# A change to a kernel

A Trainium2 kernel in raw Bass. Each change is traced through the code before it is run; then its result is given, and at the end why.

## The inputs

From the reference program:

~~~python
D_MODEL = 1024
BATCH = 1
SEQ = 512
DEPTH = 2
N_MIXERS = 2
N_META = 16
N_S5_LAYERS = (DEPTH + N_MIXERS - 1) // N_MIXERS
N_ATTN_LAYERS = DEPTH // N_MIXERS
S5_GROUP = 16
S5_GROUPS = D_MODEL // S5_GROUP
S5_STATE = 64
DT_MIN = 1e-3
DT_MAX = 1e-1
DA_HEADS = 8
DA_HEAD_DIM = D_MODEL // DA_HEADS // 2
DA_V_DIM = 2 * DA_HEAD_DIM
ROPE_THETA = 10000.0
Q_BLOCK = 128
D_FF = 256 * ((int(8 * D_MODEL / 3) + 255) // 256)
CONV_WIDTH = 3
EPS = 1e-6
kernel_name = "hybrid_s5_diffattn_convffn"
~~~

The reference program's inputs, by name, type and shape:

~~~text
x: float32 [1, 512, 1024]
meta_tokens: float32 [16, 1024]
norm_mix_gain: float32 [2, 1024]
norm_ffn_gain: float32 [2, 1024]
s5_a_re: float32 [1, 64, 64]
s5_a_im: float32 [1, 64, 64]
s5_log_dt: float32 [1, 64]
s5_b_re: float32 [1, 64, 64, 16]
s5_b_im: float32 [1, 64, 64, 16]
s5_c_re: float32 [1, 64, 16, 64]
s5_c_im: float32 [1, 64, 16, 64]
s5_d: float32 [1, 1024]
s5_w_glu: float32 [1, 1024, 2048]
s5_b_glu: float32 [1, 2048]
attn_w_qkv: float32 [1, 1024, 3072]
attn_lambda: float32 [1, 4, 64]
attn_subln_gain: float32 [1, 128]
attn_w_o: float32 [1, 1024, 1024]
ffn_w_up: float32 [2, 1024, 5632]
ffn_conv_w: float32 [2, 3, 5632]
ffn_conv_b: float32 [2, 5632]
ffn_w_down: float32 [2, 2816, 1024]
final_norm_gain: float32 [1024]
~~~

## The kernel

This version passes the check below. Parts that the changes do not touch are left out, as marked.

~~~python
import math
from contextlib import ExitStack
import numpy as np
import concourse.bass as bass
from concourse import mybir
F32 = mybir.dt.float32
F32R = mybir.dt.float32r
ACT = mybir.ActivationFunctionType
ALU = mybir.AluOpType
AX = mybir.AxisListType
P = 128
D = 1024
CT = D // P
META = 16
SEQ = 512
L = META + SEQ
# ... lines 17 to 21 left out
NK = L // T
BG = P // GC
HEADS, HD = 8, 64
# ... lines 25 to 27 left out
U_GLU, U_UP0, U_DN0, U_QKV, U_WO, U_UP1, U_DN1, U_END = 0, 16, 60, 84, 108, 116, 160, 184
ALL = ((0, 264), (264, 264))
FROM12 = ((12, 258), (270, 258))
FROM16 = ((16, 256), (272, 256))
TILES = ((0, META),) + tuple((META + P * i, P) for i in range(SEQ // P))
NT = len(TILES)
NQ = NT - 1
NS = HEADS * NQ
# ... lines 36 to 43 left out
FREE = 1
def shape_constants():
# ... lines 46 to 54 left out
    inv = (10000.0 ** (-np.arange(half, dtype=np.float32) / np.float32(half))).astype(np.float32)
    ang = (np.arange(L, dtype=np.float32)[None, :] * inv[:, None]).astype(np.float32)
# ... lines 57 to 61 left out
        self.eng, self.sem, self.base, self.k = eng, sem, 0, 0
# ... lines 63 to 72 left out
def build(nc, inp, out):
# ... lines 74 to 76 left out
    with ctx:
        def sem(name):
            return ctx.enter_context(nc.semaphore(name))
# ... lines 80 to 86 left out
        hT = at("hT", [P, CT, L], F32)
        O_HG = top[0]
        hgH = at("hgH", [P, CT, L], F32R)
        hgL = at("hgL", [P, CT, L], F32R)
        O_ACTH = top[0]
        actH = at("actH", [P, FT, L], F32R)
        O_ACTL = top[0]
        actL = at("actL", [P, FT, L], F32R)
# ... lines 95 to 103 left out
        rstd = at("rstd", [P, L], F32)
        acc = at("acc", [P, L], F32)
        sqt = at("sqt", [P, L], F32)
        u = at("u", [P, 2, L + 2], F32)
        cg = at("cg", [P, L], F32)
        cv = at("cv", [P, L], F32)
        vstage = at("vstage", [P, 4, P], F32)
        tiny = at("tiny", [P, 640], F32)
        O_SPARE = top[0]
        cs = at("cs", [P, 2, L], F32, offset=O_SPARE)
        fgain = at("fgain", [P, D], F32, offset=O_SPARE)
        qk = at("qk", [P, 4, L], F32, offset=O_ACTH)
        qk0 = at("qk0", [P, 2 * HEADS, META], F32, offset=O_ACTH + 4 * L)
        O_VTOK = O_ACTH + 4 * L + 2 * HEADS * META
        vtok = at("vtok", [P, NT, D], F32, offset=O_VTOK)
        O_OT = O_VTOK + NT * D
        oH = at("oH", [P, CT, L], F32R, offset=O_OT)
        oL = at("oL", [P, CT, L], F32R, offset=O_OT + CT * L)
        o_att = [O_OT + 2 * CT * L]
        def att(name, shape, dt=F32):
# ... lines 124 to 126 left out
            assert o_att[0] <= O_ACTL + FT * L
            return t
        Pb = att("Pb", [P, 2, L])
        Ab = att("Ab", [P, L])
        AT = att("AT", [P, NT, P])
        Ob = att("Ob", [P, 2, NQ, P])
        On = att("On", [P, NQ, P])
        S0 = att("S0", [META, 2, HEADS, META])
        P0 = att("P0", [META, 2, HEADS, META])
        A0 = att("A0", [META, HEADS, META])
        AT0 = att("AT0", [META, HEADS, META])
        O0 = att("O0", [META, HEADS, P])
        ON0 = att("ON0", [META, HEADS, P])
        f0 = att("f0", [META, 128])
# ... lines 141 to 147 left out
        ident, swap64, swap32, mask = (cst[:, i * P:(i + 1) * P] for i in range(4))
        sgn, nsgn = cst[:, 512:513], cst[:, 513:514]
        ps = ctx.enter_context(nc.psum_tensor("ps", [P, 8, 512], F32))
        def pspan(slot, spans):
            return ps[:, 2 * slot:2 * slot + 2, 0:spans[0][1]]
        def span(ap, spans):
            t0, w = spans[0]
            return ap[:, t0:t0 + 2 * w].rearrange("p (a b) -> p a b", a=2)
# ... lines 156 to 162 left out
            b0, b1 = score_base(i)
            return ps_row[:, b0:2 * b1 - b0].rearrange("p (c k) -> p c k", c=2)[:, :, 0:sum(TILES[i + 1])]
        def probs_at(i):
            return ps[:, 3, 0:(i + 1) * P], (ps[0:META, 3, 256:384], ps[0:META, 3, 256:384],
                                             ps[0:META, 3, 384:512], ps[0:META, 2, 128:256])[i]
        def out_at(i):
            return ps[:, 3, 384:512] if i < 2 else ps[:, 2, 0:P]
        def turned(h):
# ... lines 171 to 177 stand in the diff
        w_lo = sem("w_lo")
        w_used = sem("w_used")
        glu_w = inp["s5_w_glu"]
        qkv_w, wo_w = inp["attn_w_qkv"], inp["attn_w_o"]
        up_w, down_w = inp["ffn_w_up"], inp["ffn_w_down"]
        def cols(mat, c0, r0=0, nk=8):
            return mat[r0:r0 + nk * P, ds(c0, P)].rearrange("(k p) c -> p k c", p=P)
        def load_unit(sp, n, src, slot, nk=8):
            if not isinstance(n, int) or n >= 2:
# ... lines 187 to 193 left out
        def split_lo(pool, n, slot, nk=8):
            pool.wait_ge(w_hi, n + 1)
            nc.gpsimd.tensor_tensor(wL[:, slot, 0:nk], raw[:, slot % 2, 0:nk], wH[:, slot, 0:nk].bitcast(F32),
                                    ALU.subtract).then_inc(w_lo, 1)
        def unit_products(pe, n, slot, bank, xH, xL, spans, kt0, nk, first, last, ready=None):
            pe.wait_ge(w_hi, n + 1)
            pe.wait_ge(w_lo, n + 1)
            for k in range(nk):
# ... lines 202 to 204 left out
                for w, x, s0, s1 in ((wH, xH, True, False), (wH, xL, False, False), (wL, xH, False, True)):
                    for b, (t0, tw) in enumerate(spans):
                        mm = nc.tensor.matmul(ps[:, bank + b, 0:tw], w[:, slot, k, :], x[:, kt, t0:t0 + tw],
                                              start=first and k == 0 and s0,
# ... lines 209 to 219 left out
        regions = [[O_HG, O_ACTH], [O_ACTH + CT * L, O_ACTL], [O_ACTL + CT * L, O_ACTL + FT * L],
                   [O_WH + 2048, O_WH + 4096], [O_WL + 2048, O_WL + 4096], [O_SPARE, END],
                   [O_SCR + 128, O_SCR + 128 + 3 * L + 2 * (L + 2) + 2 * L - 8]]
# ... lines 223 to 277 left out
        inv = tiny[:, 16:24].rearrange("p (i c) -> p i c", c=2)
# ... lines 279 to 296 left out
        dve_seq = sem("dve_seq")
# ... lines 298 to 348 left out
        ta_set = sem("ta_set")
        tb_set = sem("tb_set")
        pw_set = sem("pw_set")
        pr_set = sem("pr_set")
        powers = sem("powers")
        cs_in = sem("cs_in")
        lam_in = sem("lam_in")
        fgain_in = sem("fgain_in")
# ... lines 357 to 362 stand in the diff
        v_set = sem("v_set")
        mask_set = sem("mask_set")
        head_in = sem("head_in")
        first = sem("first")
        sc_ps = sem("sc_ps")
        row_ps = sem("row_ps")
        max_set = sem("max_set")
        probs_set = sem("probs_set")
# ... lines 371 to 373 left out
        o_ps = sem("o_ps")
        o_set = sem("o_set")
        o_sq = sem("o_sq")
# ... lines 377 to 398 left out
        def input_powers(V, link, F, b, t):
# ... lines 400 to 405 left out
            V.tensor_tensor(F[:, :], F[:, :], t, ALU.add).then_inc(f_set, 1)
        block = ctx.enter_context(nc.Block())
        def ffn_loads(sp, l):
            nu, nd = (U_UP0, U_DN0) if l == 0 else (U_UP1, U_DN1)
            with sp.Fori(0, FT // 2) as i:
                for c in range(4):
                    load_unit(sp, i * 4 + (nu + c), cols(up_w[l], i * (2 * P) + ((c % 2) * FF + (c // 2) * P)), c)
            with sp.Fori(0, 2) as i:
# ... lines 414 to 418 left out
        def _(sp):
# ... lines 420 to 447 left out
            with sp.Fori(0, 2) as i:
# ... lines 449 to 457 left out
            sp.dma_start(cs[:, :].rearrange("p a t -> p (a t)"), consts[:, 514:514 + 2 * L]).then_inc(cs_in, 16)
            for n in range(3 * HEADS):
                load_unit(sp, U_QKV + n, cols(qkv_w[0], (n % 3) * D + (n // 3) * P), n % 4)
            with sp.Fori(0, 2) as i:
# ... lines 462 to 469 left out
        def _(pe):
# ... lines 471 to 475 left out
            for i, (src, n) in enumerate(((an[:, 0].rearrange("g a n -> g (a n)"), P),
# ... lines 477 to 479 left out
                mm = nc.tensor.transpose(ps[0:n, 1, i * G:(i + 1) * G], src, ident[0:G, 0:G])
            mm.then_inc(pro_ps, 1)
            pe.wait_ge(s_bn, 32)
            for c in range(GC):
                mm = nc.tensor.transpose(ps[:, 2 + c // 8, (c % 8) * G:(c % 8 + 1) * G],
                                         Bn[:, :, :].rearrange("g a n -> g (a n)")[:, c:2 * D:GC], ident[0:G, 0:G])
            mm.then_inc(pro_ps, 1)
            pe.wait_ge(s_cn, 32)
            for t in range(CT):
                mm = nc.tensor.transpose(ps[:, 4 + t // 4, (t % 4) * P:(t % 4 + 1) * P],
                                         Cn[:, t].rearrange("p a n -> p (a n)"), ident)
            mm.then_inc(pro_ps, 1)
            pe.wait_ge(s_vec, 16 * 8)
            for t, rows in enumerate((P, P, 96, 49)):
                mm = nc.tensor.transpose(ps[:, 0, t * P:t * P + rows], vstage[0:rows, t], ident[0:rows, 0:rows])
# ... lines 495 to 503 left out
            def x_transposes(b, par):
# ... lines 505 to 507 left out
                elif b == 0:
                    pe.wait_ge(pro_act, 3)
                for j in range(T):
                    mm = nc.tensor.transpose(ps[:, j // 4, (j % 4) * NK:(j % 4 + 1) * NK],
                                             xb[:, par, j], ident[0:NK, 0:NK])
# ... lines 513 to 515 left out
            def u_transposes(b, par):
# ... lines 517 to 521 left out
                for g in range(BG):
                    mm = nc.tensor.transpose(ps[:, 4 + g // 4, (g % 4) * NK:(g % 4 + 1) * NK],
                                             xn[:, g].rearrange("k j c -> k (j c)"), ident[0:NK, 0:NK])
                mm.then_inc(u_ps, 1)
                pe.wait_ge(f_set, b + 1)
                for g in range(BG):
                    mm = nc.tensor.transpose(ps[:, 2 + g // 4, (g % 4) * P:(g % 4 + 1) * P],
                                             F[:, g].rearrange("p j c -> p (j c)"), ident)
# ... lines 530 to 564 left out
            def z_transposes(b):
                pe.wait_ge(gelu_set, b + 1)
                for j in range(T):
                    mm = nc.tensor.transpose(ps[:, j // 4, (j % 4) * NK:(j % 4 + 1) * NK],
                                             Z2[:, j], ident[0:NK, 0:NK])
# ... lines 570 to 587 left out
            with pe.Fori(0, 2) as i:
# ... lines 589 to 606 left out
            def glu():
                with pe.Fori(0, 4) as i:
                    for q in range(2):
                        pe.wait_ge(glu_free, i * 2 + q + FREE)
                        for c in range(2):
                            unit_products(pe, i * 4 + 2 * q + c, 2 * q + c, (4, 0)[q] + 2 * c, actH, actL, ALL,
                                          0, 8, True, True, z_ready if c == 0 and q == 0 else None)
            def ffn(l, spans, spans_down):
# ... lines 615 to 629 left out
                with pe.Fori(0, FT // 2 - 1) as i:
# ... lines 631 to 633 left out
                with pe.Fori(0, 2) as i:
# ... lines 635 to 646 left out
                        y_transposes(i * 4, i * 4 + 4, 3)
            def y_transposes(ct, n, m):
                pe.wait_ge(h_new[3], n + FREE)
                free = n - 2 if m else ct
                pe.wait_ge(y_set, free + FREE)
                pe.wait_ge(y_sqs, free * 4 + FREE)
                for t in range(SEQ // P):
                    mm = nc.tensor.transpose(ps[:, m % 2, t * P:(t + 1) * P],
# ... lines 655 to 672 stand in the diff
                        pe.wait_ge(hg_lo[1], k + 1)
                    for w, x, s0, s1 in ((wH, hgH, True, False), (wH, hgL, False, False), (wL, hgH, False, True)):
                        for b, (t0, tw) in enumerate(ALL):
                            mm = nc.tensor.matmul(ps[:, unit_bank(n) + b, 0:tw], w[:, n % 4, k, :], x[:, k, t0:t0 + tw],
                                                  start=k == 0 and s0, stop=k == 7 and s1)
                if k1 == 8:
                    mm.then_inc(w_used, 1)
            def v_transposes(h):
                pe.wait_ge(v_norm, h + 1 + FREE)
                bank = unit_bank(3 * h + 2)
                for t, (t0, tn) in enumerate(TILES):
                    o = ps[0:tn, bank + 1, 0:P] if t == 0 else ps[:, bank, (t - 1) * P:t * P]
                    mm = nc.tensor.transpose(o, vt[:, t0:t0 + tn], ident)
                mm.then_inc(v_turned, 1)
            def scores(n):
# ... lines 688 to 692 left out
                if i == 0:
                    pe.wait_ge(qk_set, 2 * h + 3 + FREE)
                if i == NQ - 1 and h >= 2:
                    pe.wait_ge(o_lo, h - 1 + FREE)
                q, k = qk[:, h % 2], qk[:, 2 + h % 2]
# ... lines 698 to 714 left out
            def turn_head(h):
                pe.wait_ge(on_set, h + 1)
                pe.wait_ge(o_lo, h + FREE)
                if h >= HEADS - 2:
                    pe.wait_ge(probs_set, NS)
                for t in range(NQ):
                    mm = nc.tensor.transpose(turned(h)[:, t * P:(t + 1) * P], On[:, t], ident)
                mm.then_inc(ot_ps, 1)
            def first_scores():
                pe.wait_ge(qk_set, 2 * HEADS + 1 + FREE)
                for h in range(HEADS):
                    for c in range(2):
                        half = slice(HD * c, HD * c + HD)
                        o = ps[0:META, 4 + c, h * META:(h + 1) * META]
                        nc.tensor.matmul(o, qk0[half, h], qk0[half, HEADS + h], start=True, stop=False)
                        mm = nc.tensor.matmul(o, identB[:, 0:META], maskB[:, 0:META], start=False, stop=True)
                mm.then_inc(first, 1)
            def first_turned():
                pe.wait_ge(first, 4)
                for h in range(HEADS):
                    mm = nc.tensor.transpose(ps[0:META, 5, h * META:(h + 1) * META], A0[:, h],
                                             ident[0:META, 0:META])
                mm.then_inc(first, 1)
            def first_output():
                pe.wait_ge(first, 6)
                for h in range(HEADS):
                    mm = nc.tensor.matmul(ps[0:META, 6 + h // 4, (h % 4) * P:(h % 4 + 1) * P], AT0[:, h],
                                          vtok[0:META, 0, h * P:(h + 1) * P], start=True, stop=True)
                mm.then_inc(first, 1)
            def first_back():
                pe.wait_ge(first, 10)
                for h in range(HEADS):
                    mm = nc.tensor.transpose(ps[:, 7, h * META:(h + 1) * META], ON0[:, h], ident[0:META, 0:META])
                mm.then_inc(first, 1)
            def attend(h, i):
                n = h * NQ + i
                q_next, k_next, v_next = 3 * (h + 2), 3 * (h + 1) + 1, 3 * (h + 1) + 2
# ... lines 752 to 757 stand in the diff
                    o = probs_at(i)[1] if t == 0 else probs_at(i)[0][:, (t - 1) * P:t * P]
                    mm = nc.tensor.transpose(o, Ab[:, k0:k0 + kn], ident)
                mm.then_inc(pt_ps, 1)
                if n + 2 < NS:
                    scores(n + 2)
                if i == 0 and h >= 2:
                    turn_head(h - 2)
                if n == NS - 2:
                    turn_head(HEADS - 2)
                if i == 0 and more:
                    unit_part(k_next, 0, 4)
                elif i == 1 and more:
                    unit_part(v_next, 0, 3)
                elif i == 2 and more:
                    unit_part(v_next, 5, 7)
                elif i == 3 and more_q:
                    unit_part(q_next, 1, 5)
                if n == NS - NQ:
                    first_turned()
                if n == NS - NQ + 2:
                    first_back()
                if i == 0:
                    pe.wait_ge(v_set, h + 1 + FREE)
                pe.wait_ge(at_set, n + 1)
                for t in (*range(1, i + 2), 0):
                    kn = TILES[t][1]
                    mm = nc.tensor.matmul(out_at(i), AT[0:kn, t, :], vtok[0:kn, t, h * P:(h + 1) * P],
                                          start=t == 1, stop=t == 0)
                mm.then_inc(o_ps, 1)
                if i == 0 and more:
                    unit_part(k_next, 4, 8)
                elif i == 1 and more:
                    unit_part(v_next, 3, 5)
                elif i == 2 and more:
                    unit_part(v_next, 7, 8)
                    if more_q:
                        unit_part(q_next, 0, 1)
                elif i == 3 and more:
                    v_transposes(h + 1)
                    if more_q:
                        unit_part(q_next, 5, 8)
                if n == NS - NQ - 2:
                    first_scores()
                if n == NS - NQ:
                    first_output()
            def qkv_attention():
                unit_part(0, 0, 8)
# ... lines 805 to 816 stand in the diff
                def ready(kt):
                    if kt == 0:
                        pe.wait_ge(first, 13)
                    if kt == HEADS - 1:
                        turn_head(HEADS - 1)
                    pe.wait_ge(o_hi, kt + 1)
                    pe.wait_ge(o_lo, kt + 1 + FREE)
                for n in range(CT):
                    if n >= 4:
                        pe.wait_ge(h_new[2], n - 3 + FREE)
                    unit_products(pe, U_WO + n, n % 4, 2 * ((n + 2) % 4), oH, oL, ALL, 0, 8, True, True,
# ... lines 828 to 830 left out
            ffn(0, ALL, ALL)
# ... lines 832 to 835 left out
        def _(act):
            for s in (v_set, y_sqs):
# ... lines 838 to 954 left out
            with act.Fori(0, 2) as i:
# ... lines 956 to 964 left out
            def glu():
# ... lines 966 to 968 left out
                with act.Fori(0, 4) as i:
                    for q in range(2):
# ... lines 971 to 975 left out
                        nc.scalar.activation(span(cg, ALL), gate, ACT.Sigmoid,
                                             bias=PV[:, ds(i * 2 + (B_GLU + 8 + q), 1)]).then_inc(glu_sig, 1)
                        round_hg(0, i * 2 + q, i * 2 + (GAIN_FFN + q), (0, i * 2 + (q + 1)))
            def root(i):
                act.wait_ge(stat_ps[i], 1)
                nc.scalar.activation(span(sqt, ALL), ps[:, STAT[i]:STAT[i] + 2, 0:264], ACT.Sqrt, bias=eps_col,
                                     scale=1.0 / D).then_inc(stat_sqrt[i], 1)
            def ffn(l, spans, t0):
                nu, nd = (U_UP0, U_DN0) if l == 0 else (U_UP1, U_DN1)
                root(2 * l)
                with act.Fori(0, FT // 2) as i:
                    for q in range(2):
# ... lines 988 to 990 left out
                        nc.scalar.activation(cg[:, t0:], cg[:, t0:], ACT.Silu).then_inc(silu_set[l], 1)
                        act.wait_ge(act_set[l], i * 2 + (q + 1))
                        nc.scalar.activation(actH[:, ds(i * 2 + q, 1), t0:], cg[:, t0:].unsqueeze(1),
                                             ACT.Copy).then_inc(act_hi[l], 1)
                if l == 0:
                    with act.Fori(0, 2) as i:
# ... lines 997 to 1011 left out
            def out_squares(n):
                act.wait_ge(y_set, n + 1 + FREE)
                for t in range(SEQ // P):
                    if n + t:
                        act.wait_ge(y_sqs, 4 * n + t + FREE)
                    ins = nc.scalar.activation(ysq[:, :], ps[:, n % 2, t * P:(t + 1) * P], ACT.Square,
                                               accum_out=ysum[:, 4 * n + t:4 * n + t + 1])
                    ins.then_inc(y_sqs, 1)
# ... lines 1020 to 1029 stand in the diff
                split_hi(act, U_QKV + n + 4, n % 4, (U_QKV + n + 4) // 2)
            def v_out(h):
                act.wait_ge(v_turned, h + 1 + FREE)
                b = unit_bank(3 * h + 2)
                o = slice(h * P, (h + 1) * P)
                nc.scalar.activation(vtok[:, 1:NT, o], ps[:, b].rearrange("p (t c) -> p t c", c=P), ACT.Copy)
                nc.scalar.activation(vtok[0:META, 0:1, o], ps[0:META, b + 1:b + 2, 0:P], ACT.Copy).then_inc(v_set, 1)
            def exponentials(n):
                i = n % NQ
                act.wait_ge(max_set, n + 1)
                nk = sum(TILES[i + 1])
                for c in range(2):
                    ins = nc.scalar.activation(Pb[:, c, 0:nk], score_row(i, c), ACT.Exp, bias=nm[:, c:c + 1],
                                               scale=SCALE, accum_out=esum[:, c:c + 1])
                ins.then_inc(probs_set, 1)
            def attend(h, i):
                n = h * NQ + i
                more = h + 1 < HEADS
                if i < 2 and more:
                    rope_swap(3 * (h + 1) + i)
# ... lines 1050 to 1061 stand in the diff
                if n == NS - NQ + 1:
                    act.wait_ge(first, 8)
                    nc.scalar.activation(rt0, sq0, ACT.Sqrt, bias=eps_col[0:META], scale=1.0 / P).then_inc(first, 1)
                if n == NS - NQ + 2:
                    act.wait_ge(first, 11)
                    nc.scalar.activation(oH[:, :, 0:META], first_row, ACT.Copy, scale=sub_gain).then_inc(first, 1)
                act.wait_ge(o_set, n + 1)
                if n:
# ... lines 1070 to 1075 stand in the diff
                    v_out(h + 1)
            def head_root(h):
                act.wait_ge(o_sq, (h + 1) * NQ)
                nc.scalar.activation(hrt, hsq[h % 2], ACT.Sqrt, bias=eps_col, scale=1.0 / P).then_inc(sub_root, 1)
            def head_out(h):
                act.wait_ge(ot_ps, h + 1 + FREE)
                nc.scalar.activation(oH[:, h, META:L], turned(h), ACT.Copy, scale=sub_gain).then_inc(o_hi, 1)
            def qkv_attention():
                root(1)
                act.wait_ge(w_used, U_QKV)
                nc.scalar.activation(identB[:, :], ident, ACT.Copy)
                nc.scalar.activation(maskB[:, :], mask, ACT.Copy).then_inc(mask_set, 1)
                rope_swap(0)
                split_next(0)
# ... lines 1090 to 1097 stand in the diff
                act.wait_ge(qk_set, 2 * HEADS + 1 + FREE)
                act.dma_start(fgain[:, :], inp["final_norm_gain"].unsqueeze(0).broadcast_to([P, D])).then_inc(fgain_in, 16)
                head_root(HEADS - 1)
                head_out(HEADS - 1)
            def out_projection():
                with act.Fori(0, 2) as i:
                    for m in range(4):
                        split_hi(act, i * 4 + (U_WO + 4 + m), m, i * 2 + (U_WO // 2 + 2 + m // 2))
                        round_hg(2, i * 4 + m, i * 4 + (GAIN_FFN + 8 + m), (2, i * 4 + (m + 1)))
            glu()
            ffn(0, ALL, 0)
# ... lines 1109 to 1112 left out
            ffn(1, FROM12, META)
        @block.vector
        def _(dve):
            V = nc.vector
            link = Chain(dve, dve_seq)
            def cmul(e, lk, o, a, b, t):
# ... lines 1119 to 1123 left out
                lk(e.tensor_tensor(o[1], t[2], t[3], ALU.add))
            for s in (glu_free, *up_free, *h_new, qk_set, v_norm, o_lo, y_set):
# ... lines 1126 to 1138 left out
            link(V.tensor_scalar(sm[:, 12], sm[:, 11], 1.0 / TWO_PI, MAGIC, ALU.mult, ALU.add))
            link(V.tensor_scalar(sm[:, 13], sm[:, 12], MAGIC, None, ALU.subtract))
            link(V.scalar_tensor_tensor(sm[:, 14], sm[:, 13], -PI_A, sm[:, 11], ALU.mult, ALU.add))
            link(V.scalar_tensor_tensor(sm[:, 15], sm[:, 13], -PI_B, sm[:, 14], ALU.mult, ALU.add))
            link(V.scalar_tensor_tensor(sm[:, 14], sm[:, 13], -PI_C, sm[:, 15], ALU.mult, ALU.add))
            link(V.tensor_scalar(sm[:, 10], sm[:, 14], PI_MAX, -PI_MAX, ALU.min, ALU.max))
            link(V.scalar_tensor_tensor(sm[:, 15], sm[:, 10], -1.0, sm[:, 10], ALU.mult, ALU.max))
            V.tensor_scalar(sm[:, 6], sm[:, 15], -1.0, math.pi / 2, ALU.mult, ALU.add).then_inc(pro_dve_a, 1)
# ... lines 1147 to 1161 left out
            V.tensor_tensor(sm[:, 21], sm[:, 18], sm[:, 19], ALU.add)
# ... lines 1163 to 1167 left out
            V.tensor_tensor(sm[:, 27], sm[:, 22], sm[:, 23], ALU.add)
# ... lines 1169 to 1178 left out
            V.tensor_tensor(Bst[:, :, :], sc[0], sc[1], ALU.add)
# ... lines 1180 to 1185 left out
            V.tensor_scalar(ssq[:, 1], ssq[:, 0], 1.0 / D, EPS, ALU.mult, ALU.add).then_inc(x_ssq, 1)
# ... lines 1187 to 1207 left out
            def output_powers(b, par):
# ... lines 1209 to 1215 left out
                ins = V.tensor_tensor(e, e, t, ALU.add)
                ins.then_inc(e_set, 1)
                dve.wait_ge(e_set, b + 1)
            def rotation(b, par):
# ... lines 1220 to 1229 left out
                link(V.tensor_tensor(o, o, t, ALU.add))
            def kernel_diagonal(b):
# ... lines 1232 to 1234 left out
                link(V.tensor_tensor(d, ident[0:GC, 0:GC].unsqueeze(1).broadcast_to([GC, BG, GC]),
                                     dT[:, ds(b * BG, BG)].unsqueeze(2).broadcast_to([GC, BG, GC]), ALU.mult))
                V.tensor_tensor(k0, k0, d, ALU.add).then_inc(kp_set, 1)
# ... lines 1238 to 1242 left out
            def scan(b, par):
# ... lines 1244 to 1251 left out
                V.tensor_tensor_scan(flat(zst[:, :, :]), flat(R[:, :, :]), flat(zin[:, :, :]), 0.0,
                                     ALU.mult, ALU.add).then_inc(z_scanned, 1)
                dve.wait_ge(z_scanned, b + 1)
            def states(b, par):
# ... lines 1256 to 1260 left out
                V.tensor_tensor(Sst[:, :, :], rt1[:, :, :], rt2[:, :, :], ALU.add).then_inc(s_set, 1)
# ... lines 1262 to 1291 left out
            with dve.Fori(0, 2) as i:
# ... lines 1293 to 1303 left out
            def glu():
                dve.wait_ge(pv_set, 1)
                V.memset(acc[:, :], 0.0).then_inc(glu_free, 1)
                with dve.Fori(0, 4) as i:
                    for q in range(2):
                        p = i * 2 + q
                        dve.wait_ge(glu_sig, p + 1)
                        V.scalar_tensor_tensor(span(cv, ALL), ps[:, (4, 0)[q]:(4, 0)[q] + 2, 0:264],
                                               PV[:, ds(i * 2 + (B_GLU + q), 1)], span(cg, ALL),
                                               ALU.add, ALU.mult).then_inc(glu_free, 1)
                        dve.wait_ge(glu_free, p + 2 + FREE)
                        V.tensor_tensor(hT[:, ds(p, 1)], hT[:, ds(p, 1)], cv[:, :].unsqueeze(1),
                                        ALU.add).then_inc(h_new[0], 1)
                        split_gain(0, p, i * 2 + (GAIN_FFN + q), p + 1)
            def ffn(l, spans, spans_down, t0):
# ... lines 1319 to 1322 left out
                V.reciprocal(rstd[:, :], sqt[:, :]).then_inc(up_free[l], 1)
                dve.wait_ge(up_free[l], 1 + FREE)
                uin = [span(u[:, c, 2:2 + L], spans) for c in range(2)]
                c = (cg, cv)
                col = lambda i, k: PV[:, ds(i * 2 + k, 1)]
                with dve.Fori(0, FT // 2) as i:
                    link.enter(i, 6)
                    for q in range(2):
                        dve.wait_ge(w_used, i * 4 + (nu + 2 * q + 2))
                        V.tensor_tensor(uin[0], pspan(2 * (1 - q), spans), span(rstd, spans), ALU.mult)
                        V.tensor_tensor(uin[1], pspan(2 * (1 - q) + 1, spans), span(rstd, spans),
                                        ALU.mult).then_inc(up_free[l], 1)
                        dve.wait_ge(up_free[l], i * 2 + (q + 2) + FREE)
                        for k in range(2):
                            ins = V.tensor_scalar(c[k][:, t0:], u[:, k, 2 + t0:2 + L],
                                                  col(i, CONV_W + (3 * l + 2) * 2 * FT + k * FT + q),
                                                  col(i, CONV_B + l * 2 * FT + k * FT + q), ALU.mult, ALU.add)
                        link(ins)
                        for j in (1, 0):
                            for k in range(2):
                                ins = V.scalar_tensor_tensor(c[k][:, t0:], u[:, k, t0 + j:L + j],
                                                             col(i, CONV_W + (3 * l + j) * 2 * FT + k * FT + q),
                                                             c[k][:, t0:], ALU.mult, ALU.add)
# ... lines 1346 to 1349 left out
                        V.tensor_tensor(cg[:, t0:], cg[:, t0:], cv[:, t0:], ALU.mult).then_inc(act_set[l], 1)
                        dve.wait_ge(act_hi[l], i * 2 + (q + 1))
                        V.tensor_tensor(actL[:, ds(i * 2 + q, 1), t0:], cg[:, t0:].unsqueeze(1),
                                        actH[:, ds(i * 2 + q, 1), t0:].bitcast(F32), ALU.subtract).then_inc(act_lo[l], 1)
                link.leave(FT // 2)
                if l == 0:
                    with dve.Fori(0, 2) as i:
# ... lines 1357 to 1359 left out
                else:
                    with dve.Fori(0, 2) as i:
                        link.enter(i, 0)
                        for m in range(4):
# ... lines 1364 to 1369 left out
                            h = span(hT[:, ds(n, 1)].rearrange("p a t -> p (a t)"), spans_down)
                            V.tensor_tensor((cg, cv)[m % 2][:, 0:SEQ].rearrange("p (a b) -> p a b", a=2), h,
                                            pspan(2 + m % 2, spans_down), ALU.add).then_inc(h_new[3], 1)
# ... lines 1373 to 1377 left out
                    V.tensor_reduce(ytot, ysum.rearrange("p (n t) -> p t n", t=4), AX.X, ALU.add).then_inc(y_set, 1)
# ... lines 1379 to 1382 left out
                        V.tensor_scalar(ytok[:, t], ytok[:, t], yinv[:, t:t + 1], None, ALU.mult).then_inc(y_out, 1)
            def y_turned(n, m):
                if m == 0:
                    dve.wait_ge(fgain_in, 16)
                dve.wait_ge(yt_ps, n + 1 + FREE)
                V.tensor_tensor(ytok[:, :, ds(n * P, P)], ps[:, m % 2].rearrange("p (t c) -> p t c", c=P),
                                fgain[:, ds(n * P, P)].unsqueeze(1).broadcast_to([P, SEQ // P, P]),
                                ALU.mult).then_inc(y_set, 1)
# ... lines 1391 to 1400 stand in the diff
                V.tensor_tensor(span(vt, ALL), pspan(unit_bank(3 * h + 2) // 2, ALL), span(rstd, ALL),
                                ALU.mult).then_inc(v_norm, 1)
            def maxima(n):
                dve.wait_ge(sc_ps, n + 1)
                link(V.tensor_reduce(mx, score_rows(n % NQ), AX.X, ALU.max))
                V.tensor_scalar(nm, mx, -SCALE, None, ALU.mult).then_inc(max_set, 1)
            def difference(n):
                i = n % NQ
# ... lines 1409 to 1412 left out
                link(V.reciprocal(inv[:, i], esum))
                link(V.tensor_scalar(ratio, esum[:, 0:1], inv[:, i, 1:2], nlam, ALU.mult, ALU.mult))
                V.scalar_tensor_tensor(Ab[:, 0:nk], Pb[:, 1, 0:nk], ratio, Pb[:, 0, 0:nk],
                                       ALU.mult, ALU.add).then_inc(diff_set, 1)
                dve.wait_ge(diff_set, n + 1)
            def attend(h, i):
                n = h * NQ + i
                dve.wait_ge(pt_ps, n + 1)
                if n:
                    dve.wait_ge(o_ps, n)
                V.tensor_copy(AT[:, 1:i + 2], probs_at(i)[0].rearrange("p (t q) -> p t q", q=P))
                V.tensor_copy(AT[0:META, 0], probs_at(i)[1]).then_inc(at_set, 1)
                if n + 1 < NS:
                    difference(n + 1)
                if i < 2 and h + 1 < HEADS:
                    rope(3 * (h + 1) + i)
                if i == 3 and h + 1 < HEADS:
                    norm_v(h + 1)
                if n == NS - NQ - 1:
                    first_centred()
                if n == NS - NQ + 1:
# ... lines 1434 to 1449 stand in the diff
                    first_copied()
                if n == NS - NQ + 1:
                    first_norm()
                if n == NS - NQ + 2:
                    first_rest()
            def head_norm(h):
                dve.wait_ge(sub_root, h + 1)
                dve.wait_ge(o_set, (h + 1) * NQ)
                dve.wait_ge(ot_ps, h + FREE)
                link(V.reciprocal(hinv, hrt))
                V.tensor_tensor(On[:, :], Ob[:, h % 2], hinv.unsqueeze(2).broadcast_to([P, NQ, P]),
                                ALU.mult).then_inc(on_set, 1)
                dve.wait_ge(on_set, h + 1)
            def head_rest(h):
                dve.wait_ge(o_hi, h + 1)
                V.scalar_tensor_tensor(oL[:, h, META:L], turned(h), sub_gain, oH[:, h, META:L].bitcast(F32),
                                       ALU.mult, ALU.subtract).then_inc(o_lo, 1)
            def over(t, n):
                return t.unsqueeze(len(t.shape)).broadcast_to([*t.shape, n])
            def first_centred():
                dve.wait_ge(first, 1)
                s0 = ps[0:META, 4:6, 0:HEADS * META].rearrange("p c (h k) -> p c h k", k=META)
                link(V.tensor_reduce(mx0, s0, AX.X, ALU.max))
                V.tensor_tensor(S0[:, :], s0, over(mx0, META), ALU.subtract).then_inc(first, 1)
            def first_difference():
                dve.wait_ge(first, 3)
                link(V.tensor_reduce(sum0, P0[:, :], AX.X, ALU.add))
                link(V.reciprocal(inv0, sum0))
                link(V.tensor_tensor(ratio0, sum0[:, 0], inv0[:, 1], ALU.mult))
                link(V.tensor_scalar(ratio0, ratio0, nlam[0:META], None, ALU.mult))
                link(V.tensor_tensor(A0[:, :], P0[:, 1], over(ratio0, META), ALU.mult))
                V.tensor_tensor(A0[:, :], A0[:, :], P0[:, 0], ALU.add).then_inc(first, 1)
            def first_copied():
                dve.wait_ge(first, 5)
                V.tensor_copy(AT0[:, :], ps[0:META, 5, 0:HEADS * META]
                              .rearrange("p (h q) -> p h q", q=META)).then_inc(first, 1)
            def first_squares():
                dve.wait_ge(first, 7)
                o = ps[0:META, 6:8].rearrange("p a (h c) -> p (a h) c", c=P)
                link(V.tensor_tensor(O0[:, :], o, over(inv0[:, 0], P), ALU.mult))
                link(V.tensor_tensor(ON0[:, :], O0[:, :], O0[:, :], ALU.mult))
                V.tensor_reduce(sq0, ON0[:, :], AX.X, ALU.add).then_inc(first, 1)
            def first_norm():
                dve.wait_ge(first, 9)
                link(V.reciprocal(rinv0, rt0))
                V.tensor_tensor(ON0[:, :], O0[:, :], over(rinv0, P), ALU.mult).then_inc(first, 1)
            def first_rest():
                dve.wait_ge(first, 12)
                V.scalar_tensor_tensor(oL[:, :, 0:META], first_row, sub_gain, oH[:, :, 0:META].bitcast(F32),
                                       ALU.mult, ALU.subtract).then_inc(first, 1)
            def qkv_attention():
                dve.wait_ge(stat_sqrt[1], 1)
                dve.wait_ge(cs_in, 16)
                link(V.reciprocal(rstd[:, :], sqt[:, :]))
                V.tensor_tensor(cs[:, :], cs[:, :], rstd[:, :].unsqueeze(1).broadcast_to([P, 2, L]),
                                ALU.mult).then_inc(qk_set, 1)
                dve.wait_ge(qk_set, 1 + FREE)
# ... lines 1507 to 1510 left out
                rope(0)
                rope(1)
# ... lines 1513 to 1516 left out
                for n in range(NS):
                    attend(n // NQ, n % NQ)
                head_norm(HEADS - 1)
                head_rest(HEADS - 1)
            def out_projection():
                with dve.Fori(0, 2) as i:
                    for m in range(4):
                        n = i * 4 + m
                        dve.wait_ge(w_used, n + (U_WO + 1))
                        V.tensor_tensor(span(hT[:, ds(n, 1)].rearrange("p a t -> p (a t)"), ALL),
                                        span(hT[:, ds(n, 1)].rearrange("p a t -> p (a t)"), ALL),
                                        pspan((m + 2) % 4, ALL), ALU.add).then_inc(h_new[2], 1)
                        split_gain(2, n, i * 4 + (GAIN_FFN + 8 + m), n + 1)
            def add_down(l, ct, used, m, spans):
                dve.wait_ge(w_used, used)
                h = span(hT[:, ds(ct, 1)].rearrange("p a t -> p (a t)"), spans)
                V.tensor_tensor(h, h, pspan(2 + m % 2, spans), ALU.add).then_inc(h_new[1 + 2 * l], 1)
            glu()
            ffn(0, ALL, ALL, 0)
# ... lines 1536 to 1539 left out
            V.tensor_reduce(lam_s, t, AX.X, ALU.add).then_inc(lam_sum, 1)
            qkv_attention()
            out_projection()
            ffn(1, FROM12, FROM16, META)
        @block.gpsimd
        def _(pool):
            V = nc.gpsimd
            link = Chain(pool, pool_seq)
            def cmul(o, a, b, t):
# ... lines 1549 to 1553 left out
                link(V.tensor_tensor(o[1], t[2], t[3], ALU.add))
# ... lines 1555 to 1557 left out
            for k in range(9):
# ... lines 1559 to 1562 left out
                ins = V.tensor_tensor(pw[:, 2 * k + 1], tp[1][:, 0:G], tp[1][:, 0:G], ALU.add)
# ... lines 1564 to 1597 left out
            with pool.Fori(0, 3) as i:
# ... lines 1599 to 1605 left out
            for n in range(2):
                split_lo(pool, n, n)
            def square(i, ct, n):
                pool.wait_ge(h_new[i], n + FREE)
                link(V.tensor_tensor(sqt[:, :].unsqueeze(1), hT[:, ds(ct, 1)], hT[:, ds(ct, 1)], ALU.mult))
                V.tensor_tensor(acc[:, :], acc[:, :], sqt[:, :], ALU.add).then_inc(sq_sum[i], 1)
                pool.wait_ge(sq_sum[i], n)
            def glu():
                for n in (2, 3):
                    split_lo(pool, n, n)
                pool.wait_ge(glu_free, 1 + FREE)
                with pool.Fori(0, 4) as i:
                    link.enter(i, 2)
                    for q in range(2):
                        for c in range(2):
                            split_lo(pool, i * 4 + (4 + 2 * q + c), 2 * q + c)
                        square(0, i * 2 + q, i * 2 + (q + 1))
                link.leave(4)
            def ffn(l):
# ... lines 1625 to 1627 left out
                with pool.Fori(0, FT // 2) as i:
                    for c in range(4):
                        split_lo(pool, i * 4 + (nu + 4 + c), c)
                if l == 0:
                    with pool.Fori(0, 2) as i:
                        link.enter(i, 4)
                        for m in range(4):
                            for kc in range(3):
                                c = 3 * m + kc
                                split_lo(pool, i * 12 + (nd + 4 + c), c % 4, (8, 8, 6)[(c + 4) % 3] if c < 8 else 8)
                            square(1, i * 4 + m, i * 4 + (m + 1))
                    link.leave(2)
                if l == 1:
                    for c in range(20):
                        split_lo(pool, nd + 4 + c, c % 4, (8, 8, 6)[(c + 4) % 3])
# ... lines 1643 to 1653 stand in the diff
                    for m in range(4):
                        split_lo(pool, i * 4 + (U_WO + 4 + m), m)
                        square(2, i * 4 + m, i * 4 + (m + 1))
                link.leave(2)
            glu()
            ffn(0)
            qkv()
            out_projection()
# ... lines 1662 to 1676 left out
~~~

## The check

Each version is built for the chip and then run in the instruction-level simulator with its race detector on. The run must end, and the outputs must be finite and agree with the reference within bounds. A version can fail by a data race, a semaphore race, a deadlock, NaN or inf, wrong values, a read of memory that it has not written, or a refusal by the build. The simulator fills memory that was never written with NaN and refuses most reads of bytes that still belong to an earlier tile. The race detector takes semaphore waits and drains, with what follows from them, as order. Queue order serves between TensorE's matmuls and transposes, except in the row-tile case below; on another engine it does not order a compute instruction's write after an earlier compute instruction's read, whatever the distance. It also counts as data races, when nothing orders them, two engines on one PSUM bank and 32-partition quadrant, reads included; two matmuls from different row tiles of one tiling mode into one bank and quadrant; and two Pool instructions in which different Q7 cores both read or both write the same 16 partitions, the cores being counted from each operand's start partition. A wait on an engine's compute instruction covers its earlier compute instructions. Most reads of SBUF or PSUM bytes last written under another tensor's name are refused, padding included.

## Change 1, to the kernel above

~~~diff
--- before.py
+++ after.py
@@ -171,7 +171,8 @@
             return ps[:, 2 if h < HEADS - 2 else h - (HEADS - 2)]
         vt = u[:, 0, 2:2 + L]
         def unit_bank(n):
-            return 4 + 2 * (n % 2)
+            return 2 if n == 2 else 4 + 2 * ((n + (n > 2)) % 2)
+        rope_at = (cv[:, :], cg[:, :]), (sqt[:, :], u[:, 1, 2:2 + L])
         first_row = ps[:, 7, 0:HEADS * META].rearrange("p (h q) -> p h q", q=META)
         raw_in = [sem(f"raw_in{i}") for i in range(2)]
         w_hi = sem("w_hi")
@@ -357,6 +358,7 @@
         lam_sum = sem("lam_sum")
         lam_exp = sem("lam_exp")
         rope_sw = sem("rope_sw")
+        rope_ps = sem("rope_ps")
         qk_set = sem("qk_set")
         v_norm = sem("v_norm")
         v_turned = sem("v_turned")
@@ -655,18 +657,17 @@
                                              (cg, cv)[m % 2][:, t * P:(t + 1) * P], ident)
                 mm.then_inc(yt_ps, 1)
             def unit_part(n, k0, k1):
-                head, j = n // 3, n % 3
                 if k0 == 0:
                     pe.wait_ge(w_hi, U_QKV + n + 1)
                     pe.wait_ge(w_lo, U_QKV + n + 1)
                     if n < 2:
                         pe.wait_ge(h_new[1], CT - 1 + n + FREE)
-                    elif j == 0:
-                        pe.wait_ge(qk_set, 2 * head + 1 + FREE)
-                    elif j == 1:
-                        pe.wait_ge(v_set, head + FREE)
-                    else:
-                        pe.wait_ge(qk_set, 2 * head + 2 + FREE)
+                    elif n > 2:
+                        old = n - 3 if n < 5 else n - 2
+                        if old % 3 < 2:
+                            pe.wait_ge(rope_ps, 2 * (old // 3) + old % 3 + 1)
+                        else:
+                            pe.wait_ge(v_set, old // 3 + 1 + FREE)
                 for k in range(k0, k1):
                     if n == 0:
                         pe.wait_ge(hg_hi[1], k + 1)
@@ -752,6 +753,8 @@
                 more, more_q = h + 1 < HEADS, h + 2 < HEADS
                 if n:
                     pe.wait_ge(o_set, n)
+                else:
+                    pe.wait_ge(v_set, 1 + FREE)
                 pe.wait_ge(diff_set, n + 1)
                 for t in (*range(1, i + 2), 0):
                     k0, kn = TILES[t]
@@ -805,12 +808,13 @@
                 stat_products(1)
                 unit_part(1, 0, 8)
                 unit_part(2, 0, 8)
+                unit_part(3, 0, 4)
+                v_transposes(0)
                 pe.wait_ge(mask_set, 1)
                 scores(0)
-                unit_part(3, 0, 4)
-                v_transposes(0)
+                unit_part(3, 4, 6)
                 scores(1)
-                unit_part(3, 4, 8)
+                unit_part(3, 6, 8)
                 for n in range(NS):
                     attend(n // NQ, n % NQ)
             def out_projection():
@@ -1020,10 +1024,12 @@
             def rope_swap(n):
                 r = 2 * (n // 3) + n % 3
                 act.wait_ge(w_used, U_QKV + n + 1)
-                act.wait_ge(qk_set, r + 1 + FREE)
+                if r >= 2:
+                    act.wait_ge(qk_set, r + FREE)
+                turned_half = rope_at[r % 2][1]
                 for q in range(4):
                     p = 32 * (q ^ 1)
-                    ins = nc.scalar.activation(span(cg[32 * q:32 * q + 32], ALL),
+                    ins = nc.scalar.activation(span(turned_half[32 * q:32 * q + 32], ALL),
                                                ps[p:p + 32, unit_bank(n):unit_bank(n) + 2, 0:264], ACT.Copy)
                 ins.then_inc(rope_sw, 1)
             def split_next(n):
@@ -1050,12 +1056,6 @@
                     split_next(3 * (h + 1) + i)
                 if n + 2 < NS:
                     exponentials(n + 2)
-                if i == 0 and h:
-                    head_root(h - 1)
-                if i == 0 and h >= 2:
-                    head_out(h - 2)
-                if n == NS - 2:
-                    head_out(HEADS - 2)
                 if n == NS - NQ - 1:
                     act.wait_ge(first, 2)
                     nc.scalar.activation(P0[:, :], S0[:, :], ACT.Exp, scale=SCALE).then_inc(first, 1)
@@ -1070,6 +1070,12 @@
                     act.wait_ge(o_sq, n)
                 nc.scalar.activation(osq[:, :], Ob[:, h % 2, i], ACT.Square,
                                      accum_out=hsq[h % 2][:, i:i + 1]).then_inc(o_sq, 1)
+                if i == 0 and h >= 2:
+                    head_out(h - 2)
+                if n == NS - 2:
+                    head_out(HEADS - 2)
+                if i == 0 and h:
+                    head_root(h - 1)
                 if i == 2 and more:
                     split_next(3 * (h + 1) + 2)
                 if i == 3 and more:
@@ -1090,8 +1096,8 @@
                 rope_swap(1)
                 split_next(1)
                 split_next(2)
+                v_out(0)
                 exponentials(0)
-                v_out(0)
                 exponentials(1)
                 for n in range(NS):
                     attend(n // NQ, n % NQ)
@@ -1391,10 +1397,8 @@
             def rope(n):
                 h, j = n // 3, n % 3
                 dve.wait_ge(rope_sw, 2 * h + j + 1)
-                V.tensor_tensor(span(cv, ALL), pspan(unit_bank(n) // 2, ALL), span(cs[:, 0], ALL), ALU.mult)
-                link(V.tensor_tensor(cg[:, :], cg[:, :], cs[:, 1], ALU.mult))
-                V.tensor_tensor(qk[:, 2 * j + h % 2], cv[:, :], cg[:, :], ALU.add)
-                V.tensor_tensor(qk0[:, j * HEADS + h], cv[:, 0:META], cg[:, 0:META], ALU.add).then_inc(qk_set, 1)
+                V.tensor_tensor(span(rope_at[j][0], ALL), pspan(unit_bank(n) // 2, ALL), span(cs[:, 0], ALL),
+                                ALU.mult).then_inc(rope_ps, 1)
             def norm_v(h):
                 dve.wait_ge(w_used, U_QKV + 3 * h + 3)
                 dve.wait_ge(v_turned, h + FREE)
@@ -1434,16 +1438,16 @@
                     first_squares()
                 if n + 2 < NS:
                     maxima(n + 2)
+                dve.wait_ge(o_ps, n + 1)
+                if n:
+                    dve.wait_ge(o_sq, n)
+                V.tensor_scalar(Ob[:, h % 2, i], out_at(i), inv[:, i, 0:1], None, ALU.mult).then_inc(o_set, 1)
                 if i == 1 and h:
                     head_norm(h - 1)
                 if i == 0 and h >= 2:
                     head_rest(h - 2)
                 if n == NS - 2:
                     head_rest(HEADS - 2)
-                dve.wait_ge(o_ps, n + 1)
-                if n:
-                    dve.wait_ge(o_sq, n)
-                V.tensor_scalar(Ob[:, h % 2, i], out_at(i), inv[:, i, 0:1], None, ALU.mult).then_inc(o_set, 1)
                 if n == NS - NQ - 1:
                     first_difference()
                 if n == NS - NQ:
@@ -1643,11 +1647,22 @@
             def clear_sum(i):
                 pool.wait_ge(stat_ps[i], 1)
                 link(V.memset(acc[:, :], 0.0))
+            def rope(n):
+                h, j = n // 3, n % 3
+                straight, turned_half = rope_at[j]
+                pool.wait_ge(rope_ps, 2 * h + j + 1)
+                link(V.tensor_tensor(turned_half, turned_half, cs[:, 1], ALU.mult))
+                V.tensor_tensor(qk[:, 2 * j + h % 2], straight, turned_half, ALU.add)
+                V.tensor_tensor(qk0[:, j * HEADS + h], straight[:, 0:META], turned_half[:, 0:META],
+                                ALU.add).then_inc(qk_set, 1)
             def qkv():
                 clear_sum(1)
-                with pool.Fori(0, 6) as i:
-                    for c in range(4):
-                        split_lo(pool, i * 4 + (U_QKV + 4 + c), c)
+                for n in range(3 * HEADS):
+                    if n < 2:
+                        rope(n)
+                    split_lo(pool, U_QKV + 4 + n, n % 4)
+                    if n >= 2 and n % 3 < 2:
+                        rope(n)
             def out_projection():
                 with pool.Fori(0, 2) as i:
                     link.enter(i, 4)
~~~

### Trace

1. The hunks in order.
 a. `unit_bank`: n = 2 moves to banks 2-3, later units shift. New `rope_at` pairs (cv, cg) and (sqt, u[:,1]).
 b. New semaphore `rope_ps`.
 c. `unit_part`: waits rewritten for the new banks.
 d. PE `attend`: n = 0 waits on v_set.
 e. PE start of `qkv_attention`: v_transposes(0) moves ahead of scores(0), and unit 3 is split differently.
 f. ACT `rope_swap`: new destination and new qk_set wait.
 g. ACT `attend`: head_root and head_out move below the square.
 h. ACT: v_out(0) moves before exponentials(0).
 i. DVE `rope`: keeps only the PSUM product and increments rope_ps.
 j. DVE `attend`: the Ob product moves above head_norm and head_rest.
 k. Pool: gains `rope` (SBUF products and adds, increments qk_set), and its split loop is unrolled.

2. Bank table for (a). `return 2 if n == 2 else 4 + 2 * ((n + (n > 2)) % 2)` gives n = 0: 4, 1: 6, 2: 2, 3: 4, 4: 6, 5: 4, 6: 6, 7: 4, 8: 6. At the end, 21 is 4, 22 is 6 and 23 is 4. Formerly 23 was 4 + 2*(23 % 2) = 6 and 22 was 4. The parity of every later unit has flipped, so any other user of banks 4-7 during the last heads must be looked at (step 8).

3. Waits in (c). `old = n - 3 if n < 5 else n - 2`.
 n = 3: old 0, rope_ps 1, bank 4.
 n = 4: old 1, rope_ps 2, bank 6.
 n = 5: old 3, rope_ps 3, bank 4.
 n = 6: old 4, rope_ps 4.
 n = 7: old 5, v_set 1 + 1 + FREE = 3, which is v_out(1) on top of the initial one.
 n = 23: old 21, rope_ps 2*7 + 0 + 1 = 15, which is rope(21).
 Each names the last reader of the same bank among the units. DVE's rope follows `dve.wait_ge(rope_sw, 2 * h + j + 1)`, so ACT's read is covered too.
 For n = 2 no wait stands beyond w_hi and w_lo. Whether banks 2-3 are free then depends on STAT[1], whose lines are left out, so this stays open.

4. The first trips of (d), (e) and (h). PE runs unit 3 part, then v_transposes(0) waiting for v_norm 2. norm_v(0) on DVE sits in left-out lines, so its place against maxima(0) is not decided here. The transposes fill banks 2 and 3. `pe.wait_ge(v_set, 1 + FREE)` then holds the first probability transposes into bank 3 until v_out(0) has read. Scores of i = 0 and 1 lie in left-out lines. However, only i = NQ-1 waits on o_lo, and `turned` uses bank 2, which suggests that the first two scores avoid it.

5. qk_set counts for (f) and (k). The initial DVE increment gives 1 and the cs product gives 2. rope(0) gives 3, rope(1) 4, and all sixteen ropes give 18. rope_swap with r = 2 waits for 3, so rope(0) has finished with cg and cv. With r = 3 it waits for 4, so rope(1) has finished with u[:,1] and sqt. scores of h = 0 waits 4 and of h = 7 waits 18. DVE's two increments precede rope_ps 1 through `dve.wait_ge(qk_set, 1 + FREE)`, so the change of engine creates no rival increment. The counts close.

6. Pool order. n = 0: rope(0), split 88. n = 1: rope(1), split 89. Then split 90; split 91 with rope(3); split 92 with rope(4); and at the end split 110 with rope(22), split 111. That is 24 splits as in the old 6 × 4 loop. rope(0) needs rope_ps 1, which needs only rope_swap(0). split 91 needs ACT's split_next(3), issued in attend(0,0), while rope(3) follows rope_swap(3) in that same attend. No cycle shows. The operands are all SBUF, start at partition 0 and are F32; the Trainium skill's page on PSUM bars GpSimd only from PSUM. The link after the product holds the read of turned_half. The qk overwrite for head h comes after DVE's maxima of head h-2 through rope_ps.

7. Buffers and the moved blocks. sqt is written by DVE's rope(1) after the reciprocal and the qk_set wait that follows it. u[:,1] is last read by DVE's convolution before the final act_set, which ACT has met. In (g) and (j), head_norm(h-1) waits o_set h*4, met earlier by DVE; sub_root h comes from ACT after its square in attend(h,0), whose o_set DVE has already given. head_rest waits o_hi, given after that same square. This closes without a cycle.

8. Other users of banks 4-7 near the end. NS = 32. `if n == NS - NQ - 2: first_scores()` is n = 26, h = 6, i = 2. It writes `ps[0:META, 4 + c, h * META:(h + 1) * META]`: banks 4 and 5, columns 0-127, partitions 0-15. In that same attend `unit_part(v_next, 7, 8)` finishes v_next = 3*7 + 2 = 23, which by step 2 now stands in banks 4-5 instead of 6-7. Does anything keep first_scores back until norm_v(7) has read unit 23? Its only wait is qk_set 18, which rope(22) gives; DVE issues that head's part in attend(6,1). Nothing ties it to v_norm. PE therefore overwrites 128 columns on 16 partitions of both V banks before `norm_v(7)`, which DVE reaches in attend(6,3) after pt_ps 28, an increment issued by PE after first_scores. Head 7's V is then deterministically damaged.

9. The same banks one attend later, n = 27. DVE's order is norm_v(7), which increments v_norm to 9, then `if n == NS - NQ - 1: first_centred()`. That reads `ps[0:META, 4:6, 0:HEADS * META]` after first 1, which is already met. PE in attend(6,3) calls v_transposes(7): `pe.wait_ge(v_norm, h + 1 + FREE)` is 9, given by norm_v(7) before first_centred. It then writes bank 4 in full and bank 5 columns 0-127, the very bytes that first_centred reads. Could another wait order them? The at_set 28 increment also precedes norm_v on DVE, and the o_set waits lie earlier still. PE has no wait on first 2 until first_turned's `pe.wait_ge(first, 4)`, at n = 28. Nothing orders the two in either direction. TensorE writing and VectorE reading one bank and quadrant unordered is the collision that the Trainium skill's PSUM page describes.

10. ACT adds a second pair. P0 follows first 2, but v_out(7) waits only v_turned 9, so ACT's read of banks 4-5 may overlap DVE's subtraction in first_centred if that is late. ACT's wait on first 2 at n = 27 comes earlier in its queue and closes this pair. The pair of step 9 remains.

11. Weighing. The STAT and norm_v positions rest on unseen lines and are not counted. The flipped parity for unit 23 is certain. It gives wrong V values, and an unordered PE write against DVE's read in banks 4-5, which the race detector meets during the run. The forecast is a data race in PSUM.

Verdict before the run: it fails with a data race (chance of passing: 4 in 100).

### Result

The version failed with a data race.

~~~text
PsumBankConflict: PSUM bank conflict (core 0): PE WRITE(ps) and the earlier DVE READ(ps) both use PSUM bank 5, partitions 0-31, and nothing orders them: the earlier instruction is DVE instruction #785 and engine PE is only synchronized with DVE instructions through #784.
Prior Instruction I-9123 : DVE TensorReduce wait:S[first]>=1 out=[dt.float32@f0_86_set:[[128, 16], [1, 16]]] in=[dt.float32@ps_set+2048:[[4096, 16], [512, 2], [16, 8], [1, 16]]] op=AluOpType.max axis=AxisListType.X  update:S[dve_seq]++1
Current Instruction I-4521 :  PE Matmult wait:S[v_norm]>=9 out=[dt.float32@ps_set+2560:[[4096, 16], [1, 128]]] in=[dt.float32@cst_57_set:[[514, 128], [1, 128]], dt.float32@u_63_set+2:[[1060, 128], [1, 16]]] start_tensor_calc=True stop_tensor_calc=True is_transpose=True tile_size=(128, 32) tile_position=(0, 0) 
~~~

## Trying a fix

Steps 8 and 9 found it: the `TensorReduce` waiting on `first` 1 is `first_centred`, and the `Matmult` waiting on `v_norm` 9 is `v_transposes(7)` in bank 5. The first-row blocks must follow the flipped parity, swapping 4-5 with 6-7 throughout; that keeps the new unit rotation.

~~~diff
--- before.py
+++ after.py
@@ -174,5 +174,5 @@
             return 2 if n == 2 else 4 + 2 * ((n + (n > 2)) % 2)
         rope_at = (cv[:, :], cg[:, :]), (sqt[:, :], u[:, 1, 2:2 + L])
-        first_row = ps[:, 7, 0:HEADS * META].rearrange("p (h q) -> p h q", q=META)
+        first_row = ps[:, 5, 0:HEADS * META].rearrange("p (h q) -> p h q", q=META)
         raw_in = [sem(f"raw_in{i}") for i in range(2)]
         w_hi = sem("w_hi")
@@ -727,5 +727,5 @@
                     for c in range(2):
                         half = slice(HD * c, HD * c + HD)
-                        o = ps[0:META, 4 + c, h * META:(h + 1) * META]
+                        o = ps[0:META, 6 + c, h * META:(h + 1) * META]
                         nc.tensor.matmul(o, qk0[half, h], qk0[half, HEADS + h], start=True, stop=False)
                         mm = nc.tensor.matmul(o, identB[:, 0:META], maskB[:, 0:META], start=False, stop=True)
@@ -734,5 +734,5 @@
                 pe.wait_ge(first, 4)
                 for h in range(HEADS):
-                    mm = nc.tensor.transpose(ps[0:META, 5, h * META:(h + 1) * META], A0[:, h],
+                    mm = nc.tensor.transpose(ps[0:META, 7, h * META:(h + 1) * META], A0[:, h],
                                              ident[0:META, 0:META])
                 mm.then_inc(first, 1)
@@ -740,5 +740,5 @@
                 pe.wait_ge(first, 6)
                 for h in range(HEADS):
-                    mm = nc.tensor.matmul(ps[0:META, 6 + h // 4, (h % 4) * P:(h % 4 + 1) * P], AT0[:, h],
+                    mm = nc.tensor.matmul(ps[0:META, 4 + h // 4, (h % 4) * P:(h % 4 + 1) * P], AT0[:, h],
                                           vtok[0:META, 0, h * P:(h + 1) * P], start=True, stop=True)
                 mm.then_inc(first, 1)
@@ -746,5 +746,5 @@
                 pe.wait_ge(first, 10)
                 for h in range(HEADS):
-                    mm = nc.tensor.transpose(ps[:, 7, h * META:(h + 1) * META], ON0[:, h], ident[0:META, 0:META])
+                    mm = nc.tensor.transpose(ps[:, 5, h * META:(h + 1) * META], ON0[:, h], ident[0:META, 0:META])
                 mm.then_inc(first, 1)
             def attend(h, i):
@@ -1473,5 +1473,5 @@
             def first_centred():
                 dve.wait_ge(first, 1)
-                s0 = ps[0:META, 4:6, 0:HEADS * META].rearrange("p c (h k) -> p c h k", k=META)
+                s0 = ps[0:META, 6:8, 0:HEADS * META].rearrange("p c (h k) -> p c h k", k=META)
                 link(V.tensor_reduce(mx0, s0, AX.X, ALU.max))
                 V.tensor_tensor(S0[:, :], s0, over(mx0, META), ALU.subtract).then_inc(first, 1)
@@ -1486,9 +1486,9 @@
             def first_copied():
                 dve.wait_ge(first, 5)
-                V.tensor_copy(AT0[:, :], ps[0:META, 5, 0:HEADS * META]
+                V.tensor_copy(AT0[:, :], ps[0:META, 7, 0:HEADS * META]
                               .rearrange("p (h q) -> p h q", q=META)).then_inc(first, 1)
             def first_squares():
                 dve.wait_ge(first, 7)
-                o = ps[0:META, 6:8].rearrange("p a (h c) -> p (a h) c", c=P)
+                o = ps[0:META, 4:6].rearrange("p a (h c) -> p (a h) c", c=P)
                 link(V.tensor_tensor(O0[:, :], o, over(inv0[:, 0], P), ALU.mult))
                 link(V.tensor_tensor(ON0[:, :], O0[:, :], O0[:, :], ALU.mult))
~~~

Banks 6-7 hold unit 22, whose last reader precedes `qk_set` 18, so `first_scores` may write there. `first_output` moves to banks 4-5 behind PE's `v_set` 9 wait, which covers `v_out(7)`. The new risk is the output projection, whose unit 0 uses banks 4-5; `ready(0)` waits for `first` 13, after both readers of `first_row`, though its call likely stands in a left-out line. The run has already passed the start; only the tail is untested. Chance of passing: 86 in 100.

The patched version passed the check.

The run confirms the order of the tail, and outputs within bounds; it did not run on a chip. The patch cures the fault: all eight first-row references move together, and the change gives up nothing. `first_output` in banks 4-5 stays behind `v_set` 9. The forecast's "likely" on where `ready(0)` is called was a guess at left-out lines. Its "only the tail is untested" was too wide: the failing run had met no race before head 7's V, but none of its outputs had been compared. No hunk was tested alone.

## Why change 1 failed

The deciding rule, from the message and the check, is that two engines on one PSUM bank and quadrant need an order, reads included. A wait on `v_norm` covers `norm_v(7)` and what precedes it on DVE, not the reduction issued after it.

Before the change, V of head 7 stood in banks 6-7, apart from the first scores, and `qk_set` 18 covered unit 22's readers in 4-5. A chip can be harmed where the two accesses meet in time: the Trainium skill's PSUM page says colliding readers mostly get wrong data.

The trace in hindsight. Step 9 decided it, and the pair and bank match the message. One loose number: step 4 says the transposes "fill banks 2 and 3"; bank 2 is filled, but bank 3 receives only columns 0-127 on partitions 0-15.

These counts hold: unit 23 in bank 4, `v_norm` 9, `qk_set` 18, `pt_ps` 28. Step 8's second fault, damaged V for head 7, follows from the code, but the failing run stopped at the race before any comparison could show it. The patched version lacks it, since `first_scores` there writes banks 6-7.

Step 4's "suggests that the first two scores avoid it" was a guess, and step 3's bank 2-3 doubt rested on left-out lines. The patched version touches neither place and passed, which shows that neither made a fault in the simulator; it does not show which banks those scores use.

To carry over. When a change shifts the parity of a PSUM bank rotation, recompute the bank of each shifted unit and compare it with every hard-coded bank index used while that unit is live. Where two users share a bank, check that whichever writes later is ordered after the readers of the earlier one.
